# A change to a kernel

A Trainium2 kernel in raw Bass. Each change is traced through the code before it is run; then its result is given, and at the end why.

## The inputs

From the reference program:

~~~python
D_MODEL = 1024
BATCH = 1
SEQ = 512
DEPTH = 1
HEAD_DIM = 64
SCALE = HEAD_DIM ** -0.5
EPS = 1e-6
NEG = -1e30
DIL_PAIRS = ((128, 1), (512, 4), (2048, 16))
N_DIL_GROUPS = len(DIL_PAIRS)
HEADS_A = 8
WIDTH_A = N_DIL_GROUPS * HEADS_A * HEAD_DIM
OUT_A = HEADS_A * HEAD_DIM
ROT_DIM_A = HEAD_DIM // 4
THETA_PARTIAL = 500000.0
HEADS_B_Q = 8
HEADS_B_KV = 2
WIDTH_B_Q = HEADS_B_Q * HEAD_DIM
WIDTH_B_KV = HEADS_B_KV * HEAD_DIM
OUT_B = WIDTH_B_Q
Q_BLOCK = 128
GRID_W = 64
THETA_AXIAL = 10000.0
N_BRANCHES = 2
IN_COLS = 3 * WIDTH_A + WIDTH_B_Q + 2 * WIDTH_B_KV + N_BRANCHES * D_MODEL
N_EXPERTS = 32
TOP_K = 4
D_FF = 1024
SWIGLU_LIMIT = 7.0
SWIGLU_ALPHA = 1.702
EXPERT_BLOCK = 128
DEPTH_2 = 2
CHUNK = 64
NEG_INF = -1e30
N_BRANCH = 3
BR_WIDTH = 512
SGU_BLOCK = 128
SGU_GROUPS = 8
SGU_GROUP_DIM = BR_WIDTH // SGU_GROUPS
MLA_HEADS = 8
MLA_NOPE = 64
MLA_ROPE = 32
MLA_V = 64
MLA_QK = MLA_NOPE + MLA_ROPE
MLA_Q_RANK = 256
MLA_KV_RANK = 128
ROPE_BASE = 10000.0
def setup_inputs(seed=0):
    out = dict(first_inputs(seed))
    for name, value in second_inputs(seed + 1).items():
        if name != "x":
            out[name + "_2"] = value
    return out
def setup_inputs(seed=0):
    import zlib
    import numpy as np
    out = dict(_drawn_inputs(seed))
    spreads = {}
    factors = {'b_gate': 6.055,
     'kn_a': 4.745,
     'qn_b': 3.036,
     'b_gate_up': 3.193,
     'b_down': 3.562,
     'sgu_ln_b_2': 5.314,
     'mla_q_norm_g_2': 5.081,
     'mla_kv_norm_g_2': 3.425}
    for name, (base, spread) in spreads.items():
        noise = np.random.default_rng([zlib.crc32(name.encode()), seed]).standard_normal(out[name].shape)
        drawn = base * np.exp(spread * noise) if base else spread * noise
        out[name] = __import__('jax').numpy.asarray(drawn.astype(out[name].dtype))
    for name, factor in factors.items():
        out[name] = (out[name] * factor).astype(out[name].dtype)
    return out
~~~

## The kernel

This version passes the check below. Parts that the changes do not touch are left out, as marked.

~~~python
from contextlib import ExitStack
import numpy as np
import concourse.bass as bass
from concourse import mybir
P = 128
S = 512
TT = S // P
D = 1024
E = 64
EPS = 1e-6
NEG = -1e30
ATT_SCALE = E ** -0.5
DILATIONS = ((128, 1), (512, 4), (2048, 16))
GRID_W = 64
NE, TOPK = 32, 4
# ... lines 16 to 21 left out
MLA_SCALE = 96 ** -0.5
# ... lines 23 to 66 left out
        ("steps", np.tile(np.arange(LPE) * BS, (P, 1))),
# ... lines 68 to 70 left out
    def of(self, name):
        return self.get(name, 0)
    def step(self, by, times=1):
# ... lines 74 to 80 left out
def build(nc, A, out):
    ctx = ExitStack()
    with ctx:
        consts = constant_parts()
        AR = ctx.enter_context(nc.sbuf_tensor("arena", [P, 53200], F32))
        PS = ctx.enter_context(nc.psum_tensor("banks", [P, 8, 512], F32))
        H2D = nc.dram_tensor("h2_rows", [S, D], F32, kind="Internal").ap()
        YD = nc.dram_tensor("expert_rows", [S * TOPK, D], F32, kind="Internal").ap()
        X, HT, W, CON = 0, 4096, 8192, 12288
# ... lines 90 to 100 left out
        SC = off
        PTS = SC + 3072
        QST = PTS + 1536
        SM = QST + 1536
        GROW = SM + 1024
        BIG = GROW + 1536
        LB = BIG + 6144
        POST = MASKA
        def v(o, n, p=P, p0=0):
            return AR[p0:p0 + p, o:o + n]
        def v2(o, a, b, p=P, p0=0):
            return AR[p0:p0 + p, o:o + a * b].rearrange("p (a b) -> p a b", a=a)
# ... lines 113 to 118 left out
        hT = v2(HT, 8, S)
        Wh = [v2(W, 4, 512), v2(W + 2048, 4, 512)]
        names = ("ident_in x0_in x1_in x2_in x3_in x_nat x_done post_in gains_in const_in mask_in grow_in norm_sq norm_ms norm_sd norm_h tr tr_free "
                 "w0_in w1_in w0_free wb0_in wb1_in mm ev qk_sq qk_ms qk_sd qk_ready "
                 "biased qk sm p_rdy normed pt_rdy pt_free pv o_done "
                 "gb_in sig_in sig_out applied "
                 "h2_out logit_mm top_rdy top_exp sel_rdy pos_mm addr_rdy listed gathered gmat_rdy table_rdy "
                 "slot_in ch0 ch1 ch2 ch3 ch4 ch5 ch6 ch7 ch8 ch9 ch10 ch11 ch_free xt xt_free gu_rdy gu_out act_g sig_g act_rdy rows_out "
                 "y_rdy rsc_rdy tok_rdy scattered all_out bdown_in comb0 comb1 comb2 comb3 gt_rdy bias_added fin_mm x_out "
# ... lines 128 to 137 stand in the diff
            return count + BASE
        def apart(eng, count):
            if not isinstance(count, int):
                eng.sem_inc(SEM["seen"])
        V, AC, G, PE = nc.vector, nc.scalar, nc.gpsimd, nc.tensor
# ... lines 143 to 150 left out
        def sp_after(sp, c):
            for other in ("pe", "act", "dve", "pool"):
                sp.wait_ge(SEM[other + "_done"], c.of("fence"))
                apart(sp, c.of("fence"))
        class Stage:
            def __init__(self, counts, sp=None, pe=None, act=None, dve=None, pool=None, lead=None, fenced=True):
                self.counts = counts
                self.fenced = fenced
                self.lead = lead
                self.of_sp, self.of_pe, self.of_act, self.of_dve, self.of_pool = sp, pe, act, dve, pool
            def done(self, c):
                c.step(self.counts)
            def sp(self, sp, c):
                if self.fenced:
                    c["fence"] = c.of("fence") + 1
                if self.of_sp:
                    self.of_sp(sp, c)
                self.done(c)
            def pe(self, pe, c):
                if self.fenced:
                    fence("pe", pe, c)
                if self.of_pe:
                    self.of_pe(pe, c)
                self.done(c)
            def act(self, act, c):
                if self.fenced:
                    fence("act", act, c)
                if self.of_act:
                    self.of_act(act, c)
                self.done(c)
            def dve(self, dve, c):
                if self.fenced:
                    fence("dve", dve, c)
                if self.of_dve:
                    self.of_dve(dve, c)
                self.done(c)
            def pool(self, pool, c):
                if self.fenced:
                    fence("pool", pool, c)
                if self.of_pool:
                    self.of_pool(pool, c)
                self.done(c)
# ... lines 193 to 202 left out
        def tr_out(eng, who, c, k, dst, cnt, m=P):
            eng.wait_ge(SEM["tr"], up(c.of("tr") + k + 1))
            apart(eng, c.of("tr") + k + 1)
            src = PS[0:m, 4 + k % 4, 0:cnt * P].rearrange("p (a t) -> p a t", a=cnt)
# ... lines 207 to 212 left out
        def dense_sp(sp, c, k, src, plain=0, quartered=0, done=None):
            D_, F = c.of("D") + plain, c.of("F") + quartered
            M = c.of("M") + (plain if done is None else done)
            for h in range(2):
                dst, s_ = src(h)
                if h == 0:
                    sp.wait_ge(SEM["w0_free"], up(D_))
                    sp.wait_ge(SEM["mixed_w"], up(4 * F - 1))
                    sp.wait_ge(SEM["part_mm"], up(7 * F - 6))
                else:
                    sp.wait_ge(SEM["mm"], up(4 * M))
                    sp.wait_ge(SEM["mixed_w"], up(4 * F))
                    sp.wait_ge(SEM["part_mm"], up(7 * F - 2))
                sp.dma_start(dst, s_).then_inc(SEM["w0_in" if h == 0 else "w1_in"], 16)
        def dense_pe(pe, c, k, lhsT, kt, ncols, before=None, moving=None, early=None):
# ... lines 228 to 269 left out
            def part(self, i, w):
                return v2(self.parts[i], 2, w)
# ... lines 272 to 276 left out
            def mix(self, dve, c, f, n=512, some=(0, 1, 2, 3)):
                L, F, w = c.of("L") + f, c.of("F") + f, n // 2
                for i in some:
                    name, x, y, last_use = (("T1", "B12", "B11", 3), ("T2", "B22", "T1", 4),
                                            ("T3", "B22", "B12", 6), ("T4", "B21", "T2", 7))[i]
                    dve.wait_ge(SEM["w0_in" if i == 0 else "w1_in"], 16 * L + 16)
                    dve.wait_ge(SEM["part_mm"], up(7 * (F - 1) + last_use))
                    V.tensor_tensor(self.b(name, w), self.b(x, w), self.b(y, w), ALU.subtract).then_inc(SEM["mixed_w"], 1)
                    V.drain()
# ... lines 286 to 326 left out
            def act(self, act, c, k, f, i, n=512, across=False):
                T, F, w = c.of("T") + k, c.of("F") + f, 256 if across else n // 2
                bank, after, read = ((0, 1, 3), (2, 3, 1), (0, 4, 2), (0, 6, 0))[i]
                act.wait_ge(SEM["part_mm"], up(7 * F + after))
                act.wait_ge(SEM["ev"], up(4 * T - read))
                AC.activation(v(self.parts[i], 2 * w), PS[:, bank, 0:2 * w], ACT.Copy).then_inc(SEM["part_out"], 1)
            def dve(self, dve, c, k, f, i, dst, n=512, across=False):
                F, w = c.of("F") + f, 256 if across else n // 2
                row, col = ((0, 0), (0, 1), (1, 1), (1, 0))[i]
                if across:
                    row, col = col, row
                to = dst[:, 2 * row:2 * row + 2, w * col:w * col + w]
                def of(bank):
                    return PS[:, bank, 0:2 * w].rearrange("p (t x) -> p t x", t=2)
                bank, after, put = ((1, 2, 1), (2, 5, 3), (None, 6, 4), (3, 7, 4))[i]
                dve.wait_ge(SEM["part_mm"], up(7 * F + after))
                dve.wait_ge(SEM["part_out"], up(4 * F + put))
                one = self.part(1, w) if bank is None else of(bank)
                V.tensor_tensor(to, one, self.part((0, 2, 3, 3)[i], w), ALU.add).then_inc(SEM["ev"], 1)
        def unit(c, k, tt):
            return 4 * (c.of("T") + k) + tt + 1
# ... lines 348 to 362 left out
            def lead(self, sp, c):
                sp.dma_start(v(GROW, D), self.gain(c).partition_broadcast(P)).then_inc(SEM["grow_in"], 16)
# ... lines 365 to 416 left out
        def rotate(dst, src, tc, ts, nh, nb, half, paired=False):
# ... lines 418 to 544 left out
        QKC = {"tr": 4, "T": 1, "F": 1, "L": 1, "qk_sq": 4, "qk_ms": 4, "qk_sd": 4, "qk_ready": 4, "tile": 1}
        PARTS2 = [GAINS, MASKA + 1024, GROW + 1024, CO["ropeB_c"]]
        Q1 = Quarters([OA + 1024 * i for i in range(4)], VA, [VA + 4096 + 512 * i for i in range(4)], 0)
        def constants():
            def sp_(sp, c):
# ... lines 550 to 558 left out
        def project_first():
            first, inner = qk_tile(0, cfgA, None), qk_tile(0, cfgA, cfgA)
            qb, kb = qk_tile(6, cfgQB, cfgA, 256), qk_tile(7, cfgKB, cfgQB, 0)
            def qk_program(who):
                def run(eng, c):
# ... lines 564 to 575 left out
                    if who == "pe":
# ... lines 577 to 583 left out
                        for i in range(3):
                            dense_pe(eng, c.inside(8, {"F": 1}), 8 + i, lambda kk, tt: hT[:, kk, tt * P:(tt + 1) * P], 8, 512,
                                     None if i else turn_keys, early=None if i else turn_queries)
# ... lines 587 to 595 left out
                    if who == "dve":
                        eng.wait_ge(SEM["mask_in"], 16)
                return run
            def lead(sp, c):
                dense_sp(sp, c, 0, lambda h: rows(w_in, 8, h, 0, 512))
            def sp_(sp, c):
                sp.wait_ge(SEM["norm_h"], up(4))
                sp.dma_start(x3, A["x"][0].rearrange("(t p) d -> p t d", p=P)).then_inc(SEM["x_nat"], 16)
# ... lines 604 to 609 left out
            counts = {k: 8 * n for k, n in QKC.items()}
# ... lines 611 to 613 left out
        def attention(a):
            wide = a.get("wide")
            units = 4 * TT
            room = WIDE if wide else S
# ... lines 618 to 624 stand in the diff
                return a["turn"][u % 2]
            def score_bank(u, s):
                return 2 * s if wide else 2 * (u % 2) + s
            def stat(o, u, s, n=1):
                return v(SM + 128 + 8 * o + 2 * (u % 4) + s, n)
            def pe_(pe, c):
                def scores(u):
# ... lines 632 to 638 left out
                    last.then_inc(SEM["qk"], 1)
                def turn(u):
                    nt = tiles_of[u % TT]
                    pe.wait_ge(SEM["normed"], up(c.of("u") + u + 1))
                    for k in range(groups_of[u % TT]):
                        g = first_group[u] + k
                        pe.wait_ge(SEM["pt_free"], up(c.of("g") + g - 1))
                        for q in range(4 * k, min(2 * nt, 4 * k + 4)):
# ... lines 647 to 661 stand in the diff
                scores(1)
# ... lines 663 to 669 stand in the diff
            def act_(act, c):
                def exp(u):
                    act.wait_ge(SEM["sm"], up(c.of("u") + u + 1))
# ... lines 673 to 676 left out
                def copy(u):
                    nt = tiles_of[u % TT]
                    act.wait_ge(SEM["pv"], up(c.of("u") + u - 1))
                    for k in range(groups_of[u % TT]):
# ... lines 681 to 683 left out
                        AC.activation(v(turn_at(u) + 512 * k, n), PS[:, 4 + (c.of("g") + g) % 2, 0:n], ACT.Copy).then_inc(
# ... lines 685 to 687 left out
                for u in range(units):
                    copy(u)
                    if u + 2 < units:
                        exp(u + 2)
            def dve_(dve, c):
# ... lines 693 to 699 stand in the diff
                    for s in range(2):
                        b = score_bank(u, s)
                        sc = PS[:, b:b + 2].rearrange("p a b -> p (a b)")[:, 0:w]
                        V.tensor_tensor_reduce(out=v(prob(u, s), w), in0=sc, in1=a["mask"](p, s, i), scale=1.0,
                                               scalar=-3e38, op0=ALU.add, op1=ALU.max, accum_out=stat(2, u, s))
                    V.drain()
                    V.tensor_scalar(stat(0, u, 0, 2), stat(2, u, 0, 2), -a["scale"], None, ALU.mult).then_inc(SEM["sm"], 1)
                def norm(u):
# ... lines 708 to 712 left out
                        pr = v(prob(u, s), w)
                        last = V.tensor_scalar(pr, pr, stat(3, u, s), None, ALU.mult)
# ... lines 715 to 731 stand in the diff
            maskb = v(MASKA, MW // 2).bitcast(BF16)
            def in_token_order(o, src):
                return V.tensor_copy(v(o, S).rearrange("p (u r) -> p r u", r=4), src.rearrange("p (r u) -> p r u", r=4))
# ... lines 735 to 749 left out
            def value(p, s, i, q):
# ... lines 751 to 761 left out
        def transpose_stage(items):
            def units():
# ... lines 764 to 773 left out
            def pe_(pe, c):
                for k, tt, q, src, dst in units():
                    tr_pe(pe, c, k, [src[:, tt, (4 * q + a) * P:(4 * q + a + 1) * P] for a in range(4)])
            def dve_(dve, c):
                for k, tt, q, src, dst in units():
                    if k % 2 == 1:
                        dve.wait_ge(SEM["tr_free"], up(c.of("tr") + k))
                        apart(dve, c.of("tr") + k)
                        tr_out(dve, "dve", c, k, place(dst, q, tt), 4)
            def act2(act, c):
                for k, tt, q, src, dst in units():
                    if k % 2 == 0:
                        act.wait_ge(SEM["tr_free"], up(c.of("tr") + k))
# ... lines 787 to 812 stand in the diff
                return d4[:, :, tt * P:(tt + 1) * P]
# ... lines 814 to 821 stand in the diff
                        if h == 0:
                            pe.wait_ge(SEM["ev"], up(4 * T + tt - 3))
# ... lines 824 to 830 stand in the diff
            def pe_(pe, c0):
                def ahead(tt):
                    return lambda: turn(pe, c0, 0, tt)
                for n in range(0, 2):
# ... lines 835 to 863 stand in the diff
                    tr_out(act, "act", c0, 4 + tt, place(1, tt), 4)
            def dve_(dve, c0):
                if nbr == 2:
                    Q(c0).mix(dve, c0, 0, some=(0, 1))
                    Q(c0).sums_dve(dve)
                    Q(c0).mix(dve, c0, 0, some=(2, 3))
                else:
                    Q(c0).mix(dve, c0, 0)
                dve.wait_ge(SEM["gb_in"], 16 * c0.of("gb") + 16)
                for n in range(0, 2):
# ... lines 874 to 911 stand in the diff
            def sp_(sp, c0):
                dense_sp(sp, c0, 1, lambda h: rows(w_out(c0), 8, h, 512, 512), plain=1)
            def pe_(pe, c0):
                def copied(tt):
                    pe.wait_ge(SEM["tr_free"], up(c0.of("tr")))
                for n in range(0, 2):
                    if n == 0:
                        pe.wait_ge(SEM["tr_free"], up(c0.of("tr") - 4))
                    dense_pe(pe, c0.inside(n, {"T": 1, "L": 1}), 0, lambda kk, tt: mT[:, kk, tt * P:(tt + 1) * P], 8, 512,
                             None if n else copied, early=None if n else lambda tt: turn_last(pe, c0, tt))
            return lead, sp_, pe_
        def out_stage(mT, turn_last, w_out):
            lead, sp0, pe0 = out_products(mT, turn_last, w_out)
            def sp_(sp, c):
                sp0(sp, c)
                sp.wait_ge(SEM["mm"], up(made(c, 1, TT - 1)))
                for q in range(2, 12):
                    sp.dma_start(v(BIG + CH * q, CH), A["w_experts"][0, q]).then_inc(SEM[f"ch{q}"], 16)
                sp.wait_ge(SEM["norm_h"], up(c.of("norm_h") + 4))
                sp.dma_start(H2D.rearrange("(t p) d -> p t d", p=P), norm_ffn.hb(c)).then_inc(SEM["h2_out"], 16)
                sp.wait_ge(SEM["h2_out"], 16)
            def dve_(dve, c0):
# ... lines 934 to 938 left out
                        V.tensor_tensor(xs, xs, PS[:, tt], ALU.add).then_inc(SEM["ev"], 1)
# ... lines 940 to 942 left out
            def act_(act, c):
# ... lines 944 to 949 left out
            def pe_(pe, c):
                pe0(pe, c)
                def logits(tt):
                    pe.wait_ge(SEM["tr_free"], up(c.of("tr") + 2 * tt + 2))
                    for k in range(8):
                        last = PE.matmul(PS[:, tt, 0:NE], hT[:, k, tt * P:(tt + 1) * P],
                                         v2(WR, 8, NE)[:, k], start=(k == 0), stop=(k == 7))
                    last.then_inc(SEM["logit_mm"], 1)
# ... lines 958 to 988 left out
        def router_stage():
# ... lines 990 to 992 left out
            NOM = R + 1952
# ... lines 994 to 1005 left out
            def lead(sp, c):
                sp.dma_start(v2(WR, 8, NE), A["w_router"].rearrange("(k p) e -> p k e", p=P)).then_inc(SEM["slot_in"], 16)
                sp.dma_start(brow, A["b_router"].partition_broadcast(P)).then_inc(SEM["slot_in"], 16)
                sp.dma_start(v(BT, 512), A["b_gate_up_T"]).then_inc(SEM["slot_in"], 16)
                sp.dma_start(v(BD, D, NE), A["b_down"]).then_inc(SEM["bdown_in"], 16)
# ... lines 1011 to 1167 left out
        def part(q, k):
            return 4 * (q // 2) + 2 * (k // 4) + q % 2
# ... lines 1170 to 1435 left out
        YA, YB, YC = BIG, BIG + 2048, BIG + 4096
        def wl(name):
            return lambda c: A[name][bass.ds(c.of("layer"), 1)].rearrange("o a b -> (o a) b")
        w2 = wl("w_in_2")
        def q2(c):
            return Quarters([LB + 17258 + 1024 * i for i in range(4)], LB + 13162, PARTS2, 2 + c.of("layer"))
        def fast_hT(k0, cols, across=(), normed=False):
            def lead(sp, c):
                dense_sp(sp, c, k0, lambda h: rows(w2(c), 8, h, *cols[0]))
            def sp_(sp, c, some=None):
                for k in some or range(1, len(cols)):
                    dense_sp(sp, c, k0 + k, lambda h: rows(w2(c), 8, h, *cols[k]), quartered=k)
            def pe_(pe, c):
                for k, (c0, n) in enumerate(cols):
                    q2(c).pe(pe, c, k, k, n, k in across, norm_pre.turn_ahead(pe, norm_pre.back(c)) if normed and k == 0 else {})
            def act_(act, c, k, *parts):
                for i in parts:
                    q2(c).act(act, c, k, k, i, cols[k][1], k in across)
            def dve_(dve, c, k, dst, *parts):
                for i in parts:
                    q2(c).dve(dve, c, k, k, i, dst, cols[k][1], k in across)
                    if i == 3 and k + 1 < len(cols):
                        q2(c).mix(dve, c, k + 1, cols[k + 1][1])
            return lead, sp_, pe_, act_, dve_
# ... lines 1460 to 1552 left out
        QM, KV, DN, CQT, MQT, MKT = (LB + o for o in (0, 3072, 10240, 11904, 8192, 12288))
        CKVT, LROW = YC + 1536, CO["zeros"]
        def latent_stages():
# ... lines 1556 to 1618 left out
            def pe_(pe, c):
# ... lines 1620 to 1625 left out
            latents = Stage({"T": 2, "F": 2, "L": 2, "tr": 4}, sp=sp_, act=act_, dve=dve_, pe=pe_, lead=lead, fenced=False)
# ... lines 1627 to 1645 left out
            def act2(act, c):
                layer = c.of("layer")
                for n in range(4):
                    for tt in range(TT):
                        act.wait_ge(SEM["raised_mm"], up(raised_unit(layer, n, tt)))
                        if n < 2:
                            src = PS[:, tt, 0:384].rearrange("p (h e) -> p h e", h=4)
# ... lines 1653 to 1664 left out
            raised = Stage({}, pe=pe2, act=act2, dve=dve2, fenced=False)
            def heads():
# ... lines 1667 to 1675 left out
            def copy3(who, par):
                def run(eng, c):
                    for k, tt, hq, src, dst in heads():
                        if k % 2 == par:
                            eng.wait_ge(SEM["tr_free"], up(c.of("tr") + k))
# ... lines 1681 to 1683 left out
            turned = Stage({"tr": 16}, pe=pe3, act=copy3("act", 0), dve=copy3("dve", 1))
            def W_(i):
                return P * (i + 1)
# ... lines 1687 to 1726 stand in the diff
                return v(SC + 5120 + 256 * s, 256)
            def bias_at(p, s):
                return SC + 3072 + 1024 * (p % 2) + 512 * s
            def biases(pool, c0, pairs=(2, 3)):
                for p in pairs:
                    if p > 1:
                        pool.wait_ge(SEM["sm"], up(c0.of("u") + 4 * (p - 1)))
                    for s in range(2):
                        pool.wait_ge(SEM[f"bias_rows{s}"], 16 * (c0.of("biased") + p) + 16)
# ... lines 1736 to 1741 left out
                    G.drain().then_inc(SEM["biased"], 1)
            def rows_of(sp, c0, pairs=(2, 3)):
                for p in pairs:
                    if p:
                        sp.wait_ge(SEM["biased"], up(c0.of("biased") + p))
                    for s in range(2):
                        src = A["rel_rows"][c0.of("layer") * 8 + 2 * p + s]
                        sp.dma_start(raw(s), src).then_inc(SEM[f"bias_rows{s}"], 16)
# ... lines 1750 to 1756 stand in the diff
                "mask": lambda p, s, i: v(bias_at(p, s) + S - W_(i), W_(i))})
        def out_post_stage(mT, turn_last, w_out, YO):
            lead, products_sp, pe_ = out_products(mT, turn_last, w_out)
# ... lines 1760 to 1762 left out
            def sp_(sp, c):
                products_sp(sp, c)
            def act_(act, c):
                more = c.of("layer") == 0
                for n in range(2):
                    for tt in range(TT):
                        act.wait_ge(SEM["mm"], up(made(c, n, tt)))
                        AC.activation(v(YO + 4096 + 2048 * n + 512 * tt, 512), PS[:, tt], ACT.Square,
                                      accum_out=sq[:, 4 * n + tt:4 * n + tt + 1]).then_inc(SEM["post_sq"], 1)
                        if n:
                            act.wait_ge(SEM["post_ms"], up(c.of("post_ms") + tt + 1))
                            AC.activation(st[:, tt:tt + 1], st[:, tt:tt + 1], ACT.Sqrt).then_inc(SEM["post_sd"], 1)
# ... lines 1775 to 1781 left out
            def dve_(dve, c):
                more = c.of("layer") == 0
                dve.wait_ge(SEM["post_in"], 16 * c.of("layer") + 16)
                for n in range(2):
                    for tt in range(TT):
                        s_ = st[:, tt:tt + 1]
                        dve.wait_ge(SEM["post_sq"], up(c.of("post_sq") + 4 * n + tt + 1))
                        if n:
                            V.tensor_tensor(s_, sq[:, tt:tt + 1], sq[:, 4 + tt:5 + tt], ALU.add)
                            V.drain()
                            V.tensor_scalar(s_, s_, 1.0 / D, EPS, ALU.mult, ALU.add).then_inc(SEM["post_ms"], 1)
                        V.tensor_tensor(yo[:, tt, n * 512:(n + 1) * 512], PS[:, tt], v(POST + 512 * n, 512), ALU.mult).then_inc(SEM["ev"], 1)
                        if n:
# ... lines 1795 to 1797 left out
                            V.scalar_tensor_tensor(x3[:, tt], yo[:, tt], s_, x3[:, tt], ALU.mult, ALU.add).then_inc(SEM["x_done"], 1)
# ... lines 1799 to 1803 left out
        norm_mix = Norm(lambda c: A["norm_mix_g"], lambda c: BIG, lambda act, c, tt: act.wait_ge(SEM[f"x{tt}_in"], 16))
        norm_ffn = Norm(lambda c: A["norm_ffn_g"], lambda c: BIG, lambda act, c, tt: act.wait_ge(SEM["ev"], up(unit(c, 1, tt))))
        norm_pre = Norm(lambda c: A["pre_g_2"][bass.ds(c.of("grow") - 2, 1)].rearrange("o w -> (o w)"),
                        lambda c: BIG,
                        lambda act, c, tt: act.wait_ge(SEM["x_done"], up(4 * (c.of("grow") - 2) + tt + 1)))
# ... lines 1809 to 1815 stand in the diff
        out_1 = out_stage(mT, turn_last_1, lambda c: A["w_out"])
        route = router_stage()
        experts = expert_stage()
        combine = combine_stage()
        gating = sgu_stage()
        latents, raised, turn_latent, latent_attention = latent_stages()
# ... lines 1822 to 1830 stand in the diff
        for st in (gating, latents, raised, turn_latent, latent_attention, heads_2,
                   chunk_attention, turn_2, merge_2, out_2):
            for k, n in st.counts.items():
                per_layer[k] = per_layer.get(k, 0) + n
# ... lines 1835 to 1837 left out
        def _(sp):
# ... lines 1839 to 1855 left out
            for layer in range(0, 2):
                cl = c.inside(layer, per_layer)
                gating.sp(sp, cl)
                latents.lead(sp, cl)
                latents.sp(sp, cl)
                raised.sp(sp, cl)
                heads_2.lead(sp, cl)
# ... lines 1863 to 1869 stand in the diff
                out_2.lead(sp, cl)
                out_2.sp(sp, cl)
                if layer == 0:
                    gating.lead(sp, c.inside(1, per_layer))
# ... lines 1874 to 1876 left out
        def _(pe):
# ... lines 1878 to 1903 left out
        def _(act):
# ... lines 1905 to 1930 left out
        def _(dve):
# ... lines 1932 to 2014 left out
    A = {k: nc.dram_tensor(f"in_{k}", a.shape, mybir.dt.from_np(a.dtype), kind="ExternalInput").ap() for k, a in m.items()}
# ... lines 2016 to 2019 left out
~~~

## The check

Each version is built for the chip and then run in the instruction-level simulator with its race detector on. The run must end, and the outputs must be finite and agree with the reference within bounds. A version can fail by a data race, a semaphore race, a deadlock, NaN or inf, wrong values, a read of memory that it has not written, or a refusal by the build. The simulator fills memory that was never written with NaN and refuses most reads of bytes that still belong to an earlier tile.

## Change 1, to the kernel above

~~~diff
--- before.py
+++ after.py
@@ -128,10 +128,11 @@
                  "column_rdy gt_mm row_mm ws_in ws_rdy sgu_mm sgu_seen mla_in raised_mm raised_ev sgu_in ln_sd lat_ms lat_sd lat_rdy "
                  "bias_rows0 bias_rows1 seen post_sq post_ms post_sd "
                  "part_mm part_out mixed_w mixed_h v_sum lat_sq z_sig "
+                 "fill_w fill_mm z_out "
                  "pe_done act_done dve_done pool_done").split()
         SEM = {n: ctx.enter_context(nc.semaphore(n)) for n in names}
         BASE = 16
-        FROM_ZERO = set("ident_in mla_in x0_in x1_in x2_in x3_in x_nat post_in gains_in const_in mask_in grow_in w0_in w1_in wb0_in wb1_in h2_out gb_in gathered slot_in ch0 ch1 ch2 "
+        FROM_ZERO = set("fill_w ident_in mla_in x0_in x1_in x2_in x3_in x_nat post_in gains_in const_in mask_in grow_in w0_in w1_in wb0_in wb1_in h2_out gb_in gathered slot_in ch0 ch1 ch2 "
                         "ch3 ch4 ch5 ch6 ch7 ch8 ch9 ch10 ch11 scattered bdown_in comb0 comb1 comb2 comb3 x_out ws_in bias_rows0 "
                         "bias_rows1 seen pe_done act_done dve_done pool_done".split())
         def up(count):
@@ -618,7 +619,19 @@
             tiles_of = [a["W"](i) // P for i in range(TT)]
             groups_of = [-(-2 * nt // 4) for nt in tiles_of]
             first_group = [sum(groups_of[x % TT] for x in range(u)) for u in range(units + 1)]
-            KC = {"u": units, "g": first_group[units], "pairs": 4, "biased": 4 if a.get("sp") else 0}
+            fill = a.get("fill")
+            KC = {"u": units, "g": first_group[units], "pairs": 4, "biased": 4 if a.get("biased") else 0}
+            if fill:
+                KC["filled"] = len(fill["tiles"])
+                KC |= fill["counts"]
+            def steps_of(u):
+                for t, (first, last) in enumerate(fill["units"] if fill else ()):
+                    if first <= u <= last:
+                        n, at = last - first + 1, u - first
+                        return list(range(8 * t + at * 8 // n, 8 * t + (at + 1) * 8 // n))
+                return []
+            def value_bank(p):
+                return 6 if fill else 6 + p % 2
             def prob(u, s):
                 return SC + room * (2 * (u % 3) + s)
             def turn_at(u):
@@ -647,15 +660,26 @@
                             last = PE.transpose(PS[:, 4 + (c.of("g") + g) % 2, (q % 4) * P:(q % 4 + 1) * P],
                                                 v(prob(u, q // nt) + (q % nt) * P, P), ident)
                         last.then_inc(SEM["pt_rdy"], 1)
+                def filling(steps):
+                    for n in steps:
+                        t, kk = n // 8, n % 8
+                        if n == 0:
+                            fill["ready"](pe, c)
+                        if kk == 0:
+                            pe.wait_ge(SEM[fill["out_sem"]], up(fill["out_count"](c) + t))
+                        last = PE.matmul(PS[:, 7], fill["still"](fill["tiles"][t], kk), fill["moving"](fill["tiles"][t], kk),
+                                         start=(kk == 0), stop=(kk == 7))
+                        if kk == 7:
+                            last.then_inc(SEM["fill_mm"], 1)
                 def values(u):
                     p, i = u // TT, u % TT
                     nt = tiles_of[i]
                     if i == 0:
-                        pe.wait_ge(SEM["o_done"], up(c.of("pairs") + p - 1))
+                        pe.wait_ge(SEM["o_done"], up(c.of("pairs") + p - (0 if fill else 1)))
                     pe.wait_ge(SEM["pt_free"], up(c.of("g") + first_group[u + 1]))
                     for q in range(nt):
                         for s in range(2):
-                            last = PE.matmul(PS[E * s:E * (s + 1), 6 + p % 2, i * P:(i + 1) * P], a["value"](p, s, i, q),
+                            last = PE.matmul(PS[E * s:E * (s + 1), value_bank(p), i * P:(i + 1) * P], a["value"](p, s, i, q),
                                              v(turn_at(u) + (s * nt + q) * P, P), start=(q == 0), stop=(q == nt - 1))
                     last.then_inc(SEM["pv"], 1)
                 scores(0)
@@ -663,7 +687,10 @@
                 for u in range(units):
                     if u + 2 < units:
                         scores(u + 2)
+                    steps = steps_of(u)
+                    filling(steps[:len(steps) // 2])
                     turn(u)
+                    filling(steps[len(steps) // 2:])
                     if u:
                         values(u - 1)
                 values(units - 1)
@@ -693,7 +720,7 @@
                 def top(u):
                     p, i = u // TT, u % TT
                     w = a["W"](i)
-                    if i == 0 and a.get("sp"):
+                    if i == 0 and a.get("biased"):
                         dve.wait_ge(SEM["biased"], up(c.of("biased") + p + 1))
                     dve.wait_ge(SEM["pt_rdy"], up(c.of("g") + first_group[max(u - 2, 0)]))
                     dve.wait_ge(SEM["qk"], up(c.of("u") + u + 1))
@@ -715,17 +742,27 @@
                     last.then_inc(SEM["normed"], 1)
                 def finish(p):
                     dve.wait_ge(SEM["pv"], up(c.of("u") + TT * (p + 1)))
-                    a["finish"](p, PS[:, 6 + p % 2]).then_inc(SEM["o_done"], 1)
+                    a["finish"](p, PS[:, value_bank(p)]).then_inc(SEM["o_done"], 1)
+                def filled(u):
+                    for n in steps_of(u):
+                        if n % 8 == 7:
+                            if n == 7:
+                                fill["ready_out"](dve, c)
+                            dve.wait_ge(SEM["fill_mm"], up(c.of("filled") + n // 8 + 1))
+                            fill["out"](fill["tiles"][n // 8], PS[:, 7]).then_inc(SEM[fill["out_sem"]], 1)
                 top(0)
                 top(1)
                 norm(0)
                 for u in range(units):
+                    if u:
+                        filled(u - 1)
                     if u + 2 < units:
                         top(u + 2)
                     if u + 1 < units:
                         norm(u + 1)
-                    if u % TT == 1 and u > TT:
+                    if u % TT == (0 if fill else 1) and u >= TT:
                         finish(u // TT - 1)
+                filled(units - 1)
                 finish(3)
             return Stage(KC, pe=pe_, act=act_, dve=dve_, pool=a.get("pool"), sp=a.get("sp"))
         def attention_first():
@@ -787,26 +824,35 @@
                         apart(act, c.of("tr") + k)
                         tr_out(act, "act", c, k, place(dst, q, tt), 4)
             return Stage({"tr": total}, pe=pe_, act=act2, dve=dve_)
-        def merge_stage(base, WB, GS, nbr, yT, w_branch, w_gate, gate_bias, gb_at, Q):
+        def merge_stage(base, WB, GS, nbr, yT, w_branch, w_gate, gate_bias, gb_at, Q, early=None):
             merged = v2(base, TT, D)
-            KC = {"T": 2 * nbr, "M": nbr, "F": nbr, "L": nbr, "B": nbr, "sig": 4 * nbr}
-            wb = [v2(WB, 2, 512), v2(WB + 1024, 2, 512)]
+            over = 1 if early else 0
+            KC = {"T": 2 * nbr - over, "M": nbr, "F": nbr - over, "L": nbr - over, "B": nbr, "sig": 4 * nbr}
+            def wb(n, b, h):
+                return v2((GS if over and not n + b else WB) + 1024 * h, 2, 512)
+            def of_gates(n, b):
+                return b if n else b - over
+            def gate_at(n, b, tt):
+                return GS + 512 * tt if n or b >= over else early(tt)
             def gate_weights(c0, n, b):
                 return lambda h: rows(w_gate[0](c0), 8, h, n * 512 + w_gate[1] + b * D, 512)
             def lead(sp, c0):
-                dense_sp(sp, c0, 0, gate_weights(c0, 0, 0))
+                dense_sp(sp, c0, 0, gate_weights(c0, 0, over))
+            def branch_weights(sp, c0, n, b):
+                src = w_branch(c0, b).rearrange("(k p) n -> p k n", p=P)
+                for h in range(2):
+                    sp.dma_start(wb(n, b, h), src[:, 2 * h:2 * h + 2, n * 512:n * 512 + 512]).then_inc(SEM[f"wb{h}_in"], 16)
             def sp_(sp, c0):
                 sp_after(sp, c0)
                 sp.dma_start(v(gb_at, nbr * D), gate_bias(c0).partition_broadcast(P)).then_inc(SEM["gb_in"], 16)
                 for n in range(0, 2):
                     c = c0.inside(n, KC)
                     for b in range(nbr):
-                        if n + b:
-                            dense_sp(sp, c, b, gate_weights(c0, n, b), quartered=b, done=-n * nbr)
-                        sp.wait_ge(SEM["mm"], up(4 * (c.of("M") + b)))
-                        src = w_branch(c0, b).rearrange("(k p) n -> p k n", p=P)
-                        for h in range(2):
-                            sp.dma_start(wb[h], src[:, 2 * h:2 * h + 2, n * 512:n * 512 + 512]).then_inc(SEM[f"wb{h}_in"], 16)
+                        if n or b > over:
+                            dense_sp(sp, c, b, gate_weights(c0, n, b), quartered=of_gates(n, b), done=-n * nbr)
+                        if n or b >= over:
+                            sp.wait_ge(SEM["mm"], up(4 * (c.of("M") + b)))
+                            branch_weights(sp, c0, n, b)
             merged_3, turned = merged, v2(base + 4096, 8, S)
             def place(n, tt):
                 d4 = turned[:, 4 * n:4 * n + 4]
@@ -814,8 +860,8 @@
             def turn(pe, c0, n, tt):
                 pe.wait_ge(SEM["applied"], up(c0.inside(n, KC).of("sig") + 4 * (nbr - 1) + tt + 1))
                 tr_pe(pe, c0, 4 * n + tt, [merged_3[:, tt, (4 * n + a) * P:(4 * n + a + 1) * P] for a in range(4)])
-            def branch(pe, c, b):
-                T, F, B = c.of("T") + 2 * b + 1, c.of("F") + b + 1, c.of("B") + b
+            def branch(pe, c, n, b):
+                T, F, B = c.of("T") + b + of_gates(n, b) + 1, c.of("F") + of_gates(n, b) + 1, c.of("B") + b
                 for h in range(2):
                     pe.wait_ge(SEM[f"wb{h}_in"], 16 * B + 16)
                     for tt in range(TT):
@@ -824,7 +870,7 @@
                             if tt == 0:
                                 pe.wait_ge(SEM["part_out"], up(4 * F))
                         for q in range(2):
-                            last = PE.matmul(PS[:, tt], yT[b][:, 2 * h + q, tt * P:(tt + 1) * P], wb[h][:, q],
+                            last = PE.matmul(PS[:, tt], yT[b][:, 2 * h + q, tt * P:(tt + 1) * P], wb(n, b, h)[:, q],
                                              start=(h + q == 0), stop=(h + q == 2))
                         if h == 1:
                             last.then_inc(SEM["mm"], 1)
@@ -835,29 +881,36 @@
                     c = c0.inside(n, KC)
                     for b in range(nbr):
                         hooks = {(2, 0): ahead(0), (2, 1): ahead(1), (4, 0): ahead(2), (4, 1): ahead(3)} if n and not b else {}
-                        Q(c).pe(pe, c, 2 * b, b, hooks=hooks)
-                        branch(pe, c, b)
+                        if n or b >= over:
+                            Q(c).pe(pe, c, b + of_gates(n, b), of_gates(n, b), hooks=hooks)
+                        branch(pe, c, n, b)
             def act_(act, c0):
                 for n in range(0, 2):
                     c = c0.inside(n, KC)
                     for b in range(nbr):
                         def sig(tt):
                             act.wait_ge(SEM["sig_in"], up(c.of("sig") + 4 * b + tt + 1))
-                            g = v(GS + 512 * tt, 512)
+                            g = v(gate_at(n, b, tt), 512)
                             AC.activation(g, g, ACT.Sigmoid).then_inc(SEM["sig_out"], 1)
+                        def part(i):
+                            Q(c).act(act, c, b + of_gates(n, b), of_gates(n, b), i)
+                        if not n and b < over:
+                            for tt in range(TT):
+                                sig(tt)
+                            continue
                         def back(tt):
                             if n and not b:
                                 tr_out(act, "act", c0, tt, place(0, tt), 4)
-                        Q(c).act(act, c, 2 * b, b, 0)
-                        Q(c).act(act, c, 2 * b, b, 1)
+                        part(0)
+                        part(1)
                         back(0)
                         back(1)
-                        Q(c).act(act, c, 2 * b, b, 2)
+                        part(2)
                         back(2)
                         back(3)
                         sig(0)
                         sig(1)
-                        Q(c).act(act, c, 2 * b, b, 3)
+                        part(3)
                         sig(2)
                         sig(3)
                 for tt in range(TT):
@@ -874,38 +927,39 @@
                     c = c0.inside(n, KC)
                     for b in range(nbr):
                         def result(i):
-                            Q(c).dve(dve, c, 2 * b, b, i, v2(GS, TT, 512))
+                            Q(c).dve(dve, c, b + of_gates(n, b), of_gates(n, b), i, v2(GS, TT, 512))
                         def logits(tt):
                             g = v(GS + 512 * tt, 512)
                             V.tensor_tensor(g, g, v(gb_at + b * D + n * 512, 512), ALU.add).then_inc(SEM["sig_in"], 1)
                         def apply(tt):
                             dve.wait_ge(SEM["sig_out"], up(c.of("sig") + 4 * b + tt + 1))
                             dve.wait_ge(SEM["mm"], up(made(c, b, tt)))
-                            g = v(GS + 512 * tt, 512)
+                            g = v(gate_at(n, b, tt), 512)
                             m = v(base + tt * D + n * 512, 512)
                             V.tensor_tensor(g if b else m, g, PS[:, tt], ALU.mult).then_inc(SEM["ev"], 1)
                             if b:
                                 V.drain()
                                 V.tensor_tensor(m, m, g, ALU.add)
                             V.drain().then_inc(SEM["applied"], 1)
-                        result(0)
-                        result(1)
-                        V.drain()
-                        logits(0)
-                        logits(1)
-                        result(2)
-                        result(3)
-                        V.drain()
-                        logits(2)
-                        logits(3)
-                        if n * nbr + b + 1 < 2 * nbr:
-                            Q(c).mix(dve, c, b + 1)
+                        if n or b >= over:
+                            result(0)
+                            result(1)
+                            V.drain()
+                            logits(0)
+                            logits(1)
+                            result(2)
+                            result(3)
+                            V.drain()
+                            logits(2)
+                            logits(3)
+                            if n * nbr + b + 1 < 2 * nbr:
+                                Q(c).mix(dve, c, of_gates(n, b) + 1)
                         for tt in range(TT):
                             apply(tt)
-            merge = Stage({"T": 4 * nbr, "M": 2 * nbr, "F": 2 * nbr, "L": 2 * nbr, "B": 2 * nbr, "sig": 8 * nbr, "gb": 1, "tr": 8}, sp=sp_, pe=pe_, act=act_, dve=dve_, lead=lead)
+            merge = Stage({"T": 4 * nbr - over, "M": 2 * nbr, "F": 2 * nbr - over, "L": 2 * nbr - over, "B": 2 * nbr, "sig": 8 * nbr, "gb": 1, "tr": 8}, sp=sp_, pe=pe_, act=act_, dve=dve_, lead=lead)
             def turn_last(pe, c, tt):
                 turn(pe, c.inside(1, {"sig": -8 * nbr, "tr": -8}), 1, tt)
-            return merge, turn_last, turned
+            return merge, turn_last, turned, branch_weights
         def out_products(mT, turn_last, w_out):
             def lead(sp, c0):
                 dense_sp(sp, c0, 0, lambda h: rows(w_out(c0), 8, h, 0, 512))
@@ -1687,40 +1741,58 @@
             def finish(p, ps):
                 o = v(YB + p * 512, S)
                 return V.tensor_tensor(o, ps, o, ALU.mult)
-            return latents, raised, turned, attention({"turn": (PTS, PTS + 1024), "scale": MLA_SCALE, "W": W_, "finish": finish,
+            def z_weights(kk):
+                return v(QM + 512 * kk, 512) if kk < 6 else v(QST + 512 * (kk - 5), 512)
+            def z_sp(sp, c):
+                sp_after(sp, c)
+                src = w2(c).rearrange("(k p) n -> p k n", p=P)[:, :, bass.ds(4000, 512)]
+                sp.dma_start(v2(QM, 6, 512), src[:, 0:6]).then_inc(SEM["fill_w"], 16)
+                sp.dma_start(v2(QST + 512, 2, 512), src[:, 6:8]).then_inc(SEM["fill_w"], 16)
+            z_fill = {"tiles": (0, 1, 2, 3), "units": ((2, 5), (6, 9), (10, 12), (13, 15)), "counts": {"fw": 2, "z_out": 4},
+                      "ready": lambda pe, c: pe.wait_ge(SEM["fill_w"], 16 * c.of("fw") + 32),
+                      "still": lambda t, kk: z_weights(kk)[:, t * P:(t + 1) * P], "moving": lambda t, kk: hT[:, kk],
+                      "out_sem": "z_out", "out_count": lambda c: c.of("z_out"), "ready_out": lambda dve, c: None,
+                      "out": lambda t, ps: V.tensor_copy(v(YC + 512 * t, 512), ps)}
+            return latents, raised, turned, attention({"fill": z_fill, "sp": z_sp, "turn": (PTS, PTS + 1024), "scale": MLA_SCALE, "W": W_, "finish": finish,
                 "scores": lambda p, s, i: [(v(MQT + s * 512 + p * 1024 + i * P, P, 96),
                                             v(MKT + s * 512 + p * 1024, W_(i), 96), 0, W_(i))],
                 "value": lambda p, s, i, q: v(KV + q * 1280 + p * 320 + s * 160 + 96, E),
                 "mask": lambda p, s, i: v(CO["chunk_mask"] + S - W_(i), W_(i))})
         CQK, CV = LB, LB + 4096
+        GATE_W, GATE_B = LB + 8192, LB + 12288
+        def early_gate(tt):
+            return LB + (6656, 7680, 6144, 7168)[tt]
         def chunk_stages():
             c0s = 1952 + 512
-            lead, sp0, pe_, act0, dve0 = fast_hT(0, [(c0s + 1536, 512), (c0s, 512), (c0s + 512, 512), (c0s + 1024, 512)],
-                                                        across=(0, 1, 2))
+            lead, sp0, pe_, act0, dve0 = fast_hT(0, [(c0s, 512), (c0s + 512, 512), (c0s + 1024, 512)], across=(0, 1))
             def sp_(sp, c):
                 sp_after(sp, c)
                 rows_of(sp, c, (0,))
                 sp0(sp, c, (1,))
                 rows_of(sp, c, (1,))
-                sp0(sp, c, (2, 3))
+                src = w2(c).rearrange("(k p) n -> p k n", p=P)[:, :, bass.ds(4512, 512)]
+                sp.dma_start(v2(GATE_W, 8, 512), src).then_inc(SEM["fill_w"], 16)
+                sp.dma_start(v(GATE_B, 512), A["gate_b_2"][bass.ds(c.of("layer"), 1)].rearrange("o w -> (o w)")[0:512].partition_broadcast(P)).then_inc(
+                    SEM["fill_w"], 16)
+                sp0(sp, c, (2,))
             def act_(act, c):
-                act0(act, c, 0, 0, 1, 2, 3)
-                for tt in (2, 3, 0, 1):
-                    act.wait_ge(SEM["ev"], up(unit(c, 0, 2 if tt > 1 else 3)))
-                    AC.activation(v(YC + 512 * tt, 512), v(SC + 512 * tt, 512), ACT.Sigmoid).then_inc(SEM["z_sig"], 1)
-                for k in range(1, 4):
+                act0(act, c, 0, 0, 1, 2)
+                for tt in range(TT):
+                    AC.activation(v(SC + 512 * tt, 512), v(YC + 512 * tt, 512), ACT.Sigmoid).then_inc(SEM["z_sig"], 1)
+                act0(act, c, 0, 3)
+                for k in range(1, 3):
                     act0(act, c, k, 0, 1, 2, 3)
             def dve_(dve, c):
                 q2(c).mix(dve, c, 0)
-                dve0(dve, c, 0, v2(SC, TT, 512), 0, 1, 2, 3)
-                for n, q in enumerate((2, 3, 0, 1)):
+                dve0(dve, c, 0, v2(CQK, TT, 512), 0, 1, 2, 3)
+                for n in range(TT):
                     dve.wait_ge(SEM["z_sig"], up(6 * c.of("layer") + 3 + n))
-                    V.tensor_tensor(v(YC + 512 * q, 512), v(YC + 512 * q, 512), v(SC + 512 * q, 512), ALU.mult)
-                for k in range(1, 4):
-                    dve0(dve, c, k, v2(CQK + 2048 * (k - 1), TT, 512), 0, 1, 2, 3)
+                    V.tensor_tensor(v(YC + 512 * n, 512), v(YC + 512 * n, 512), v(SC + 512 * n, 512), ALU.mult)
+                for k in range(1, 3):
+                    dve0(dve, c, k, v2(CQK + 2048 * k, TT, 512), 0, 1, 2, 3)
             def pool_(pool, c):
                 biases(pool, c, (0, 1))
-            heads = Stage({"T": 4, "F": 4, "L": 4}, sp=sp_, pe=pe_, act=act_, dve=dve_, lead=lead, pool=pool_)
+            heads = Stage({"T": 3, "F": 3, "L": 3}, sp=sp_, pe=pe_, act=act_, dve=dve_, lead=lead, pool=pool_)
             def W_(i):
                 return P * (i + 1)
             def raw(s):
@@ -1750,7 +1822,17 @@
             def finish(p, ps):
                 o = v(YC + p * 512, S)
                 return V.tensor_tensor(o, ps, o, ALU.mult)
-            return heads, attention({"turn": (LB + 6144, LB + 7168), "scale": ATT_SCALE, "W": W_, "finish": finish, "pool": biases, "sp": rows_of,
+            def chunk_sp(sp, c):
+                merge_2.lead(sp, c)
+                rows_of(sp, c)
+                sp.wait_ge(SEM["qk"], up(c.of("u") + 4 * TT))
+                branch_weights_2(sp, c, 0, 0)
+            gate_fill = {"tiles": (0, 1, 2, 3), "units": ((0, 3), (4, 7), (8, 11), (12, 15)), "counts": {"fw": 2},
+                         "ready": lambda pe, c: pe.wait_ge(SEM["fill_w"], 16 * c.of("fw") + 32),
+                         "still": lambda t, kk: hT[:, kk, t * P:(t + 1) * P], "moving": lambda t, kk: v(GATE_W + 512 * kk, 512),
+                         "out_sem": "sig_in", "out_count": lambda c: c.of("sig"), "ready_out": lambda dve, c: None,
+                         "out": lambda t, ps: V.tensor_tensor(v(early_gate(t), 512), ps, v(GATE_B, 512), ALU.add)}
+            return heads, attention({"fill": gate_fill, "biased": True, "turn": (LB + 13162, LB + 14186), "scale": ATT_SCALE, "W": W_, "finish": finish, "pool": biases, "sp": chunk_sp,
                 "scores": lambda p, s, i: [(v(CQK + p * 512 + i * P, P, E, E * s),
                                             v(CQK + 2048 + p * 512, W_(i), E, E * s), 0, W_(i))],
                 "value": lambda p, s, i, q: v(CV + q * 512 + p * P + s * E, E),
@@ -1809,7 +1891,7 @@
         mixed = first_norm()
         heads_1 = project_first()
         dilated, grouped = attention_first()
-        merge_1, turn_last_1, mT = merge_stage(
+        merge_1, turn_last_1, mT, _ = merge_stage(
             BIG + 4096, BIG + 12288, BIG + 14336, 2, [v2(OA, 4, S), v2(OB, 4, S)], lambda c, b: A["w_proj_a"] if b == 0 else A["w_proj_b"],
             (lambda c: w_in, 5376), lambda c: A["b_gate"], BIG + 16384,
             lambda c: Quarters([BIG + 18432, BIG + 19456, BIG + 20480, BIG + 25600], BIG, PARTS2, 1))
@@ -1822,9 +1904,9 @@
         heads_2, chunk_attention = chunk_stages()
         YT = [v2(LB, 4, S), v2(YB, 4, S), v2(YC, 4, S)]
         turn_2 = transpose_stage([(v2(YA, TT, 512), YT[0], 4)])
-        merge_2, turn_last_2, mT2 = merge_stage(
+        merge_2, turn_last_2, mT2, branch_weights_2 = merge_stage(
             LB + 4096, PTS, LB + 2048, 3, YT, lambda c, b: A["w_branch_2"][bass.ds(c.of("layer"), 1)].rearrange("o n c d -> (o n) c d")[b],
-            (w2, 4512), lambda c: A["gate_b_2"][bass.ds(c.of("layer"), 1)].rearrange("o w -> (o w)"), SC, q2)
+            (w2, 4512), lambda c: A["gate_b_2"][bass.ds(c.of("layer"), 1)].rearrange("o w -> (o w)"), SC, q2, early_gate)
         out_2 = out_post_stage(mT2, turn_last_2, wl("w_out_2"), LB)
         output = output_stage()
         per_layer = {"layer": 1}
@@ -1863,7 +1945,6 @@
                 turn_latent.sp(sp, cl)
                 latent_attention.sp(sp, cl)
                 heads_2.sp(sp, cl)
-                merge_2.lead(sp, cl)
                 chunk_attention.sp(sp, cl)
                 turn_2.sp(sp, cl)
                 merge_2.sp(sp, cl)
~~~

### Trace

1. Inventory in diff order.
   - Semaphores `fill_w` (from zero), `fill_mm` and `z_out` are added.
   - `attention` gains `fill`, `steps_of` and `value_bank`. `biased` replaces `sp` as the condition.
   - PE gains `filling` on bank 7. `values` and `finish` use bank 6 when filling. DVE gains `filled`, and `finish` moves to `u % TT == 0`.
   - `merge_stage` gains `early` and `over`, with new counts T, F, L, a per-call `wb`, `gate_at` and `of_gates`.
   - Latent attention gets `z_fill` and `z_sp`, using QM, QST+512 and YC.
   - Heads drop one projection and load GATE_W and GATE_B. The chunk turn buffers move to LB+13162.
   - `chunk_sp` takes over `merge_2.lead` and loads branch weights into GS.

2. Addresses relative to SC: PTS 3072, QST 4608, SM 6144, GROW 7168, BIG 8704, LB 14848. YC is BIG+4096..BIG+6144, which ends at LB.

3. Do the z weights overlap live data? `z_weights(0..5)` covers LB..LB+3072, and KV starts at LB+3072. Weights 6 and 7 are at QST+512..QST+1536, ending at SM. The second latent turn buffer is PTS+1024..PTS+2048 = QST+512. The probabilities take SC..SC+3072. All are disjoint. QM held queries until the transposes finished; `sp_after(sp, c)` waits for every engine's fence before the DMA.

4. YC receives raw z, while CKVT = YC+1536 was used by `latents` and `raised`. `turned` and the attention are both fenced, so those reads are over. The latent `finish` touches only YB.

5. Weight semaphore. Latent waits `16*0+32`. KC adds `fw: 2`, so chunk waits `16*2+32 = 64`. `per_layer` carries 4, so layer 1 waits 96 and then 128. Two DMAs share it, but only their total is awaited. The second pair is issued after the `sp_after` in heads, so it cannot help meet the earlier wait.

6. Steps. Window (2,5) gives two steps a unit, one before `turn` and one after. Window (10,12) gives 2, 3, 3 and covers 16..23. Window (13,15) ends with step 31 at unit 15, after `turn(15)`. Chunk windows end at 3, 7, 11 and 15. No step is lost.

7. Can the fill deadlock? Tile 0 ends at unit 5 after `turn(5)`, which needs norm(5), done in DVE trip 4. DVE trip 6 starts with `filled(5)`. PE trip 6 issues `scores(8)` and waits `up(z_out+1)`, which DVE gives once tile 0 completes. `scores(8)` needs the banks of unit 6, whose top ran in DVE trip 4 and whose exponential follows `sm`. No cycle appears. At the end, `filled(15)` needs only PE's trip 15, before `finish(3)`.

8. Bank 6 now serves every pair. At trip u=4, DVE does top(6), norm(5), then `finish(0)`, waiting for `values(3)`. PE issues that in trip 4 after `turn(4)`, whose norm is already done. `values(4)` in PE trip 5 waits `pairs + 1`, which finish(0) supplies. `turn(5)` before it needs norm(5), done before finish(0). The loop closes for p=1,2 in the same way. p=0 waits for all earlier pairs.

9. Is bank 7 a conflict? PE starts tile t only after `out_count + t` DVE reads, and DVE reads after `fill_mm`. Scores use banks 0 to 3, turns 4 and 5, values 6. The Trainium skill's PSUM page says a `first_mm` clears bits in the written bank and quadrants alone, so a group open in bank 7 survives starts in other banks. Only one group at a time is open there.

10. Values of z: column 4000 = 2464+1536, the dropped projection. Stationary weights with moving `hT` give features by tokens, the layout `finish` uses at YC+512p. `AC.activation(v(SC + 512 * tt, 512), v(YC + 512 * tt, 512)...)` reads across a fence. DVE multiplies after `z_sig` 3+n, and the two earlier increments per layer keep `6*layer` right.

11. Heads act order: parts 0..2, four sigmoids, part 3. DVE's result 2 needs the fourth `part_out`; the sigmoids wait for nothing from DVE, so it arrives. Destinations CQK+2048k put values at CV for k=2.

12. GATE_W is LB+8192..12288 and GATE_B ends at LB+12800. Mixed weights begin at LB+13162. MQT and MKT lay there, but the load follows `sp_after`. Turn buffers end at LB+15210 and overwrite only spent mixed weights across a fence.

13. Early gates occupy LB+6144..8192, above CV's end at LB+6144. Merge writes m at LB+4096, 5120, 6144 and 7168 for n=0. Gates are at 6656, 7680, 6144, 7168: tiles 2 and 3 are in place, while tiles 0 and 1 sit in slots written only at n=1. No unread gate is overwritten.

14. Branch weights go to LB+2048..4096, which held chunk keys. `sp.wait_ge(SEM["qk"], up(c.of("u") + 4 * TT))` lets the DMA start after all 16 score units. `turn_2` writes LB..2048. Does a gate result overwrite these weights early? Results for b=1 wait for `part_mm`, from quarters that PE issues after `branch(0,0)`. The Trainium skill's TensorE page says matmuls complete in program order, so that write is late enough.

15. Merge counts, n=0: branch 0 has T=c.T+0-1+1=c.T. b=1: gate k=1, branch T=2. b=2: 3 and 4. n=1 begins at 5, and the stage's count is 11 = 12-1. Loads: lead, (0,2), then three = 5. Mixes: initial, f=1, f=2, then f=1, f=2 from base 2 = 5. With `over` zero, each expression reduces to the old one for `merge_1`.

16. `sig_in`: attention adds four, starting from `c.of("sig")`. Merge's b=0 consumes those four and KC still counts 24, so later waits agree. `applied` also gets 24. `wb` B is 0 for the preloaded weights, and the next load waits `mm` up(4(M+1)). No two loads compete.

17. `merge_2.lead` keeps its place before `rows_of`, with the same F and M. The biased waits remain for chunk through `"biased": True`; latent has none. Whether the first attentions carried `sp` stands in lines left out. The fence body is left out too.

18. Legality: DVE takes one PSUM operand in each `out`. Outputs are 512 fp32, one bank. Three more semaphores stay below the 256 on the core, of which some are reserved.

19. Forecast: no fault is found. The riskiest new access is the DMA of branch weights over the chunk keys, closed by the `qk` wait for 16 units. The remaining risk is in unprinted lines.

Verdict before the run: it passes the check (chance of passing: 86 in 100).

### Result

The version passed the check.

## Why change 1 passed

A near version failed with a semaphore race:

~~~text
SemaphoreRace: SP (I-505) increments semaphore 121:wb0_in from 80 to 96 and is not ordered after PE (I-5174)'s wait for it >= 80, which can be met by SP (I-498) (incremented it to 80) and also by this update: on hardware the wait may pass after either.
~~~

From that version to this one:

~~~diff
--- before.py
+++ after.py
@@ -852,6 +852,5 @@
                             dense_sp(sp, c, b, gate_weights(c0, n, b), quartered=of_gates(n, b), done=-n * nbr)
                         if n or b >= over:
-                            if n or b > over:
-                                sp.wait_ge(SEM["mm"], up(4 * (c.of("M") + b)))
+                            sp.wait_ge(SEM["mm"], up(4 * (c.of("M") + b)))
                             branch_weights(sp, c0, n, b)
             merged_3, turned = merged, v2(base + 4096, 8, S)
~~~

The early preload is the delicate place. `chunk_sp` now issues `branch_weights_2(sp, c, 0, 0)`, so branch 0's increment of `wb0_in` comes before the merge stage. With 4 loads counted by `merge_1`, layer 0 starts at `B` = 4, and `branch(0, 0)` waits `16 * B + 16` = 80. The next load, for `n` = 0, `b` = 1, raises the count from 80 to 96.

In this version that load follows `sp.wait_ge(SEM["mm"], up(4 * (c.of("M") + b)))`. With `b` = 1 it needs four `mm` increments from branch 0. Each is attached to an `h == 1` matmul, which PE issues after its waits on both `wb0_in` and `wb1_in`. Both waits have passed before SP increments again.

The near version skipped the wait at `n` = 0, `b` = `over`, which in `merge_2` is `b` = 1. Its message names the increment 80 to 96 against PE's wait for 80, which by the counts above is the `b` = 1 load of layer 0 against `branch(0, 0)`. The rule, from the message, is that an increment able to meet an older wait that did not count it must be ordered after that wait or after the increments that the wait counted. Separate buffers, `GS` for the preload and `WB` afterwards, do not supply that order.

The preload's overwrite of chunk keys is held separately by the wait on `qk` for 16 units.

The trace in hindsight. The forecast was right. Step 16 decided this point: it named the `mm` wait, but only as "No two loads compete", without testing the wait on `wb0_in` against the second increment. Step 19 ranked the key overwrite as riskiest, which the `qk` wait named in step 14 does close.

Step 16 is false in "B is 0 for the preloaded weights": `B` is 4 in layer 0, giving the wait for 80, and 10 in layer 1, giving 176. Only the offset `b` is 0. Its "KC still counts 24" is also loose: the merge `KC` has `"sig": 4 * nbr` = 12 for each `n`, and the 24 is the stage's `8 * nbr`.

Step 10's two earlier `z_sig` increments and step 7's reuse of score banks rested on left-out lines. Step 17 left the `sp` key of the first attentions and the fence body open. The pass settles these for the simulator; a chip run is not run.

To carry over. When a load is hoisted ahead of its stage and shares a counting semaphore with the loads that follow, check that the next increment is ordered after the consumer's wait for the earlier count or after the increments that this wait counted, even where the two loads use different buffers.
